# A change to a kernel

A Trainium2 kernel in Tile. Each change is traced through the code before it is run; then its result is given, and at the end why.

## The inputs

From the reference program:

~~~python
D_MODEL = 1024
BATCH = 1
SEQ = 1024
DEPTH = 1
N_META = 16
MLA_HEADS = 8
Q_LORA = 768
KV_LORA = 256
QK_NOPE = 128
QK_ROPE = 64
V_HEAD = 128
ROPE_THETA = 10000.0
Q_BLOCK = 128
NEG_INF = -1e30
SSD_INNER = 2 * D_MODEL
SSD_HEAD_DIM = 64
SSD_HEADS = SSD_INNER // SSD_HEAD_DIM
SSD_GROUPS = 4
SSD_HEADS_PER_GROUP = SSD_HEADS // SSD_GROUPS
SSD_STATE = 128
SSD_CONV = 4
SSD_CONV_DIM = SSD_INNER + 2 * SSD_GROUPS * SSD_STATE
CHUNK = 128
DT_MIN = 0.001
DT_MAX = 0.1
D_FF = 2816
FFN_CONV = 3
LN_EPS = 1e-5
RMS_EPS = 1e-6
DEEPNORM_ALPHA = (2 * DEPTH) ** 0.25
DEEPNORM_BETA = (8 * DEPTH) ** -0.25
IN_SIZES = (Q_LORA, KV_LORA, QK_ROPE, SSD_INNER, SSD_CONV_DIM, SSD_HEADS, D_MODEL, D_MODEL)
IN_COLS = sum(IN_SIZES)
kernel_name = "hybrid_mla_ssd_gated_deepnorm"
_first_inputs = setup_inputs
_narrow_inputs = setup_inputs
~~~

The reference program's inputs, by name, type and shape:

~~~text
x: float32 [1, 1024, 1024]
meta_tokens: float32 [16, 1024]
emb_ln_g: float32 [1024]
emb_ln_b: float32 [1024]
w_in: float32 [1, 1024, 8288]
q_norm_g: float32 [1, 768]
w_q_b: float32 [1, 768, 1536]
kv_norm_g: float32 [1, 256]
w_kv_b: float32 [1, 256, 2048]
w_o_attn: float32 [1, 1024, 1024]
ssd_conv_w: float32 [1, 4, 3072]
ssd_conv_b: float32 [1, 3072]
dt_bias: float32 [1, 32]
a_log: float32 [1, 32]
d_skip: float32 [1, 32]
ssd_norm_g: float32 [1, 2048]
w_o_ssd: float32 [1, 2048, 1024]
w_out: float32 [1, 1024, 1024]
ln1_g: float32 [1, 1024]
ln1_b: float32 [1, 1024]
w_up: float32 [1, 1024, 5632]
ffn_conv_w: float32 [1, 3, 5632]
ffn_conv_b: float32 [1, 5632]
w_down: float32 [1, 2816, 1024]
ln2_g: float32 [1, 1024]
ln2_b: float32 [1, 1024]
~~~

## The kernel

This version passes the check below. Parts that the changes do not touch are left out, as marked.

~~~python
from contextlib import ExitStack
import numpy as np
import concourse.bass as bass
import concourse.tile as tile
from concourse import mybir
from concourse._compat import with_exitstack
F32 = mybir.dt.float32
F32R = mybir.dt.float32r
I32 = mybir.dt.int32
AF = mybir.ActivationFunctionType
ALU = mybir.AluOpType
AX = mybir.AxisListType
P = 128
D = 1024
NMETA = 16
SEQ = 1024
T = NMETA + SEQ
KT = D // P
Q_LORA, KV_LORA, ROPE = 768, 256, 64
HEADS = 8
SSD_INNER, GROUPS, STATE, SHEADS = 2048, 4, 128, 32
DFF = 2816
NFF = DFF // P
LN_EPS, RMS_EPS = 1e-5, 1e-6
ALPHA = 2.0 ** 0.25
SCALE = (128 + 64) ** -0.5
NEG = -1e30
C0 = (0, 348, 696)
C1 = (348, 696, 1040)
E0 = (0, 344, 692)
NEED = 14
OUT0 = NMETA
S = 116
NSC = 9
QT = []
# ... lines 36 to 41 left out
O_Q, O_KV, O_PE = 0, 768, 1024
O_Z = 1088
O_X = O_Z + SSD_INNER
O_B = O_X + SSD_INNER
O_C = O_B + GROUPS * STATE
O_DT = O_C + GROUPS * STATE
O_GA = O_DT + SHEADS
O_GS = O_GA + D
B_Q, B_KV, B_DT = 0, 6, 8
B_B, B_C, B_X, B_Z, B_GA, B_GS = 9, 13, 17, 33, 49, 57
N_WIN = 65
_VC = {}
_n = 0
for _name, _w in (("emb_g", 8), ("emb_b", 8), ("q_g", 6), ("kv_g", 2), ("cw", 96), ("cb", 24),
                  ("sg", 16), ("dsk", 16), ("ln1_g", 8), ("ln1_b", 8), ("fw", 132), ("fb", 44),
                  ("dtb", 1), ("alog", 1)):
    _VC[_name] = _n
    _n += _w
NVC = _n
_CC = {}
_n = 0
for _name, _w in (("ident", 128), ("smask", 116), ("rot", 128), ("dup", 128), ("duprot", 128),
                  ("amask", 116)):
    _CC[_name] = _n
    _n += _w
NCC = _n
NCC1 = _CC["rot"]
FF_PARTS = ((0, 4), (4, 8), (8, 12), (12, 16), (16, 20), (20, 22))
G_ATT = 3
G_C = 4
G_D = 3
WPRIO = (35, 400)
FHEAD = 1
XPRIO = None
LATB = 7
EVD = 4
GSI = ((1,),(1,),(1,),(1,))
DCUT = ((0, 256), (256, 512), (512, 768), (768, 1024))
MAGIC = float(0x5F3759DF)
LOG1P = [1.0 / (2 * k + 1) for k in range(9)]
@with_exitstack
def tile_hybrid(ctx: ExitStack, tc: tile.TileContext, x, vecs, consts, cos, sin, win, wqb, wk, wv,
                woa, wos, wout, wup, wdn, wdl, ln2, out, dbg=None, stop=None):
    nc = tc.nc
    PS = bass.MemoryType.PSUM
    cp = ctx.enter_context(tc.tile_pool(name="const", bufs=1))
    wp = ctx.enter_context(tc.tile_pool(name="w", bufs=2))
    psum = {}
    def cut_psum(g):
        if psum:
            psum["s"].close()
        psum["s"] = ctx.enter_context(ExitStack())
        for k, b in (("g", g), ("c", 8 - g)):
            psum[k] = psum["s"].enter_context(tc.tile_pool(name=f"ps{k}", bufs=b, space=PS, reuse_waits="tile"))
    wprio = [WPRIO[0]]
    cut_psum(3)
    sm = ctx.enter_context(tc.tile_pool(name="sm", bufs=3))
    dr = ctx.enter_context(tc.tile_pool(name="dr", bufs=1, space=bass.MemoryType.DRAM))
    def dump(name, ap):
        if dbg is not None and name in dbg:
            nc.sync.dma_start(dbg[name], ap)
    V = cp.tile([P, NVC], F32, name="V")
    K = cp.tile([P, NCC1], F32, name="K")
    nc.scalar.dma_start(K, consts[:, :NCC1])
    nc.scalar.dma_start(V, vecs)
    ident = K[:, _CC["ident"]:_CC["ident"] + P]
    smask = K[:S, _CC["smask"]:_CC["smask"] + S]
    def vec(name, i=0, rows=P):
        return V[:rows, _VC[name] + i:_VC[name] + i + 1]
    ones = cp.tile([P, P], F32, name="ones")
    nc.vector.memset(ones, 1.0)
    hv = {}
    for nm in ("dsk", "sg"):
        hv[nm] = cp.tile([P, 16], F32, name=f"half_{nm}")
        nc.vector.tensor_scalar(hv[nm], V[:, _VC[nm]:_VC[nm] + 16], 0.5, None, ALU.mult)
    def f32(ap):
        return ap.bitcast(F32)
    def load_w(src, kt, ncol=P, wq=wp):
        with tc.high_priority(wprio[0]):
            raw = wp.tile([P, KT * P], F32, name="wraw", tag="wraw", bufs=2)
            nc.sync.dma_start(raw[:, :kt * ncol], src)
            per = 512 // ncol
            parts = -(-kt // per)
            per = -(-kt // parts)
            res = []
            for k0 in range(0, kt, per):
                n = min(per, kt - k0)
                h = wq.tile([P, 512], F32R, name="wh", tag="wh", bufs=4)
                l = wq.tile([P, 512], F32R, name="wl", tag="wl", bufs=4)
                r = raw[:, k0 * ncol:(k0 + n) * ncol]
                nc.scalar.copy(h[:, :n * ncol], r)
                nc.vector.tensor_sub(l[:, :n * ncol], r, f32(h[:, :n * ncol]))
                for j in range(n):
                    res.append((h[:, j * ncol:(j + 1) * ncol], l[:, j * ncol:(j + 1) * ncol]))
        return res
    def mm3(ps, lhs, rhs):
        n = len(lhs)
        for k in range(n):
            (ah, al), (bh, bl) = lhs[k], rhs[k]
            nc.tensor.matmul(ps, ah, bh, start=(k == 0), stop=False)
            nc.tensor.matmul(ps, al, bh, start=False, stop=False)
            nc.tensor.matmul(ps, ah, bl, start=False, stop=(k == n - 1))
    def gtile():
        return psum["g"].tile([P, 512], F32, name="g", tag="g")
    def ctile():
        return psum["c"].tile([P, 512], F32, name="c", tag="c")
    def split(H, L, src):
        nc.scalar.copy(H, src)
        nc.vector.tensor_sub(L, src, f32(H))
    def inv_root(ss, n, scale, eps):
# ... lines 152 to 156 left out
        v, r, t = (sm.tile([P, 4], F32, name=nm, tag=nm) for nm in ("iv", "ir", "it"))
# ... lines 158 to 161 left out
        for _ in range(3):
# ... lines 163 to 173 left out
    def rsqrt(r, v, t):
        nc.scalar.activation(r, v, AF.Ln)
        nc.scalar.activation(r, r, AF.Exp, scale=-0.5)
        nc.vector.tensor_mul(t, r, r)
        nc.vector.tensor_mul(t, t, v)
        nc.vector.tensor_scalar(t, t, -0.5, 1.5, ALU.mult, ALU.add)
        nc.vector.tensor_mul(r, r, t)
    def rsqrt_col(r, var, eps, v, t, w):
        nc.vector.tensor_scalar(v[:w], var, eps, None, ALU.add)
        nc.vector.tensor_scalar(r[:w].bitcast(I32), v[:w].bitcast(I32), -0.5, MAGIC, ALU.mult, ALU.add)
        nc.vector.tensor_scalar(v[:w], v[:w], -0.5, None, ALU.mult)
        for _ in range(3):
            nc.vector.scalar_tensor_tensor(t[:w], r[:w], r[:w], v[:w], ALU.mult, ALU.mult)
            nc.vector.scalar_tensor_tensor(r[:w], t[:w], 1.5, r[:w], ALU.add, ALU.mult)
    def pool(name, bufs, side=None):
        return tc.tile_pool(name=name, bufs=bufs, side=side, reuse_waits="tile")
    def dtile(name, shape):
        return dr.tile(shape, F32, name=name)
    h_d = [[dtile(f"h_d{k}_{c}", [P, 352]) for c in range(3)] for k in range(KT)]
    o_d = [dtile(f"o_d{k}", [P, T]) for k in range(HEADS - 2)]
# ... lines 194 to 197 left out
    kr_d = dtile("kr_d", [64, T])
    dt_d = dtile("dt_d", [64, T])
    cs_d = dtile("cs_d", [64, 3 * 348])
    sp = ctx.enter_context(tc.tile_pool(name="ssdc", bufs=1))
    tok = sp.tile([S, NSC, 64], F32, name="tok")
    def lo(c):
        return max(C0[c], NEED)
    h = [[None] * 3 for _ in range(KT)]
    def hs(c, t0, t1):
        return [tuple(a[:, t0 - E0[c]:t1 - E0[c]] for a in h[k][c]) for k in range(KT)]
# ... lines 208 to 215 left out
    for c in range(3):
# ... lines 217 to 219 left out
        for t0 in starts:
            xt = pa.tile([P, D], F32, name="xt", tag="xt", bufs=9)
            with tc.high_priority(XPRIO if c == 0 else None):
                nc.sync.dma_start(xt, x[t0:t0 + P])
            st = pa.tile([P, 2, 6], F32, name="st", tag="st")
            mv = pa.tile([P, 2], F32, name="mv", tag="mv", bufs=4)
            rs, ve, nw = (pa.tile([P, 1], F32, name=nm, tag=nm, bufs=4) for nm in ("rs", "ve", "nw"))
# ... lines 227 to 233 left out
        for f in range(KT):
# ... lines 235 to 237 left out
            H = py1.tile([P, 352], F32R, name="h", tag="h")
            L = py1.tile([P, 352], F32R, name="h", tag="h")
            t = p1.tile([P, 352], F32, name="ht", tag="lat", bufs=LATB)
# ... lines 241 to 249 left out
    def xtile(dt=F32R):
        return px.tile([P, 352], dt, name="a", tag="a")
# ... lines 252 to 255 left out
    def square_sum(ss, c, src, n):
        if ss[c] is None:
            ss[c] = p1.tile([P, 348], F32, name="lss", tag="lss", bufs=6)
            nc.scalar.activation(ss[c][:, :n], src, AF.Square)
        else:
            sq = p1.tile([P, 348], F32, name="lsq", tag="lsq", bufs=2)
            nc.scalar.activation(sq[:, :n], src, AF.Square)
            nc.vector.tensor_add(ss[c][:, :n], ss[c][:, :n], sq[:, :n])
    def rms_factor(r, ss, n, width):
        ps = ctile()
        nc.tensor.matmul(ps[:, :n], ones, ss[:, :n], start=True, stop=True)
        v = p1.tile([P, 348], F32, name="lv", tag="lv", bufs=1)
        nc.vector.tensor_scalar(v[:, :n], ps[:, :n], 1.0 / width, RMS_EPS, ALU.mult, ALU.add)
        rsqrt(r, v[:, :n], ss[:, :n])
    kvlat = [[None] * 3 for _ in range(2)]
    qlat = [[None] * 3 for _ in range(6)]
    kss, qss = [None] * 3, [None] * 3
    raw = {}
    def kv_latent(m, c, W):
        n = C1[c] - C0[c]
        ps = gtile()
        mm3(ps[:, :n], W, hs(c, C0[c], C1[c]))
        q = p1.tile([P, 352], F32, name="lat", tag="lat", bufs=LATB)
        nc.scalar.copy(q[:, :n], ps[:, :n])
        square_sum(kss, c, q[:, :n], n)
        raw[m, c] = q
    def kv_norm(c):
        n = C1[c] - C0[c]
        r = inv_root(kss[c], n, 1.0 / KV_LORA, RMS_EPS)
        for m in range(2):
            q = raw[m, c]
            nc.vector.scalar_tensor_tensor(q[:, :n], q[:, :n], vec("kv_g", m), r, ALU.mult, ALU.mult)
            H, L = xtile(), xtile()
            split(H[:, :n], L[:, :n], q[:, :n])
            kvlat[m][c] = (H, L)
    def dt_keys(c, W):
        n = C1[c] - C0[c]
        ps = gtile()
        mm3(ps[:, :n], W, hs(c, C0[c], C1[c]))
        k = p1.tile([P, 348], F32, name="kr", tag="kr", bufs=1)
        nc.scalar.copy(k[64:, :n], ps[64:, :n])
        nc.scalar.activation(k[:64, :n], ps[:64, :n], AF.Identity, bias=vec("dtb", 0, 64))
        nc.sync.dma_start(kr_d[:, C0[c]:C1[c]], k[64:, :n])
        nc.sync.dma_start(dt_d[:, C0[c]:C1[c]], k[:64, :n])
    def q_latent(m, c, W):
        n = C1[c] - lo(c)
        ps = gtile()
        mm3(ps[:, :n], W, hs(c, lo(c), C1[c]))
        H, L = xtile(), xtile()
        nc.scalar.activation(H[:, :n], ps[:, :n], AF.Copy, scale=vec("q_g", m))
        nc.vector.scalar_tensor_tensor(L[:, :n], ps[:, :n], vec("q_g", m), f32(H[:, :n]), ALU.mult, ALU.subtract)
        square_sum(qss, c, ps[:, :n], n)
        qlat[m][c] = (H, L)
    W = [load_w(win[b], KT, wq=q) for b, q in ((B_KV, wp), (B_KV + 1, wp), (B_DT, pw), (B_Q, pw))]
# ... lines 310 to 315 left out
    for m in range(1, 6):
        W = load_w(win[B_Q + m], KT, wq=pw if m % 2 else wp)
        for c in range(3):
            q_latent(m, c, W)
    qn_r = pq.tile([P, T], F32, name="qn_r")
# ... lines 321 to 327 left out
    p2 = eB.enter_context(pool("B2", 1))
    p2r = eB.enter_context(pool("rope", 1))
    K1 = p2r.tile([P, NCC - NCC1], F32, name="K1")
    nc.sync.dma_start(K1, consts[:, NCC1:])
    rotm, dupm, duprot, amask = (K1[a:b, _CC[nm] - NCC1:_CC[nm] - NCC1 + w] for nm, a, b, w in
                                 (("rot", 0, P, P), ("dup", 0, 64, P), ("duprot", 0, 64, P), ("amask", 0, S, S)))
    cost = p2r.tile([P, T], F32, name="cost")
    sint = p2r.tile([P, T], F32, name="sint")
    nc.sync.dma_start(cost, cos)
    nc.sync.dma_start(sint, sin)
    oh = [[None] * 3 for _ in range(HEADS)]
    ot6 = []
    def projected(name, W, lat, kt, lo_, bufs, factor=None):
        res = []
        for c in range(3):
            n = C1[c] - lo_(c)
            ps = gtile()
            mm3(ps[:, :n], W, [tuple(a[:, :n] for a in lat[k][c]) for k in range(kt)])
            H = p2.tile([P, 348], F32R, name=name, tag=name, bufs=bufs)
            L = p2.tile([P, 348], F32R, name=name, tag=name, bufs=bufs)
            src = ps[:, :n]
            if factor is not None:
                t = p2.tile([P, 348], F32, name="rt", tag="rt", bufs=2)
                nc.vector.tensor_mul(t[:, :n], src, factor[:, lo_(c):C1[c]])
                src = t[:, :n]
            split(H[:, :n], L[:, :n], src)
            res.append((H, L))
        return res
    for pr in range(HEADS // 2):
        W = load_w(wqb[HEADS + pr], 6)
        qst = [[], []]
        for c in range(3):
# ... lines 360 to 363 left out
            qr = p2.tile([P, 348], F32, name="qr", tag="qr", bufs=2)
            nc.vector.tensor_mul(qr[:, :n], ps[:, :n], qn_r[:, sl])
            rp = ctile()
            nc.tensor.matmul(rp[:, :n], rotm, qr[:, :n], start=True, stop=True)
            t = p2.tile([P, 348], F32, name="rt", tag="rt", bufs=2)
            nc.vector.tensor_mul(qr[:, :n], qr[:, :n], cost[:, sl])
            nc.vector.tensor_mul(t[:, :n], rp[:, :n], sint[:, sl])
            nc.vector.tensor_add(qr[:, :n], qr[:, :n], t[:, :n])
            for hh in range(2):
                st = p2.tile([P, 348], F32R, name="qst", tag="qst", bufs=8)
# ... lines 374 to 377 left out
        if pr == 0:
            kph = p2.tile([P, T], F32R, name="kph")
            kpl = p2.tile([P, T], F32R, name="kpl")
            for c in range(3):
                n = C1[c] - C0[c]
                sl = slice(C0[c], C1[c])
                k = p2.tile([64, 348], F32, name="krl", tag="qr", bufs=2)
                nc.sync.dma_start(k[:, :n], kr_d[:, sl])
                k1, k2 = ctile(), ctile()
                nc.tensor.matmul(k1[:, :n], dupm, k[:, :n], start=True, stop=True)
                nc.tensor.matmul(k2[:, :n], duprot, k[:, :n], start=True, stop=True)
                t = p2.tile([P, 348], F32, name="rt", tag="rt", bufs=2)
                t2 = p2.tile([P, 348], F32, name="rt", tag="rt", bufs=2)
                nc.vector.tensor_mul(t[:, :n], k1[:, :n], cost[:, sl])
                nc.vector.tensor_mul(t2[:, :n], k2[:, :n], sint[:, sl])
                nc.vector.tensor_add(t[:, :n], t[:, :n], t2[:, :n])
                split(kph[:, sl], kpl[:, sl], t[:, :n])
        W = load_w(wv[pr], 2, 256)
        vt = []
        for j in range(NSC):
# ... lines 398 to 401 left out
            v = p2.tile([S, 256], F32, name="v", tag="v", bufs=15)
            nc.scalar.copy(v[:w], ps[:w, :256])
            vt.append(v)
        for hh in range(2):
            hd = 2 * pr + hh
            kn = projected("kn", load_w(wk[hd], 2), kvlat, 2, lambda c: C0[c], 8)
            qn = projected("qn", load_w(wqb[hd], 6), qlat, 6, lo, 10, qn_r)
            if hd == HEADS - 1:
                for k in [HEADS - 2, *range(HEADS - 2)]:
                    for c in range(3):
                        n = C1[c] - lo(c)
                        if k == HEADS - 2:
                            of = ot6[c]
                        else:
                            of = p2.tile([P, 348], F32, name="of", tag="of", bufs=6)
                            nc.sync.dma_start(of[:, :n], o_d[k][:, lo(c):C1[c]])
                        H, L = xtile(), xtile()
                        split(H[:, :n], L[:, :n], of[:, :n])
                        oh[k][c] = (H[:, :n], L[:, :n])
            for c in range(3):
                a0 = lo(c)
                n = C1[c] - a0
                Pt = []
                for _, q0, m in [t for t in QT if t[0] == c]:
                    nk = q0 + m
                    o = q0 - a0
                    mx, nm, rs, al, ri = (p2.tile([P, 4], F32, name=t_, tag=t_, bufs=4) for t_ in
                                          ("mx", "nm", "rs", "al", "ri"))
                    pts, kcs = [], []
                    for z in range(c + 1):
                        kc = min(nk, C1[z]) - C0[z]
                        kx = min(max(kc + kc % 2, 256), C1[z] - C0[z])
                        s = ctile()
                        st, (qh, ql), (kh, kl) = qst[hh][c], qn[c], kn[z]
                        so = s[:m, :kx]
                        sl = slice(C0[z], C0[z] + kx)
                        a = slice(64 * hh, 64 * hh + 64)
                        nc.tensor.matmul(so, qh[:, o:o + m], kh[:, :kx], start=True, stop=False)
                        nc.tensor.matmul(so, qh[:, o:o + m], kl[:, :kx], start=False, stop=False)
                        nc.tensor.matmul(so, ql[:, o:o + m], kh[:, :kx], start=False, stop=False)
                        nc.tensor.matmul(so, st[:, o:o + m], kph[:, sl], start=False, stop=False)
                        nc.tensor.matmul(so, st[a, o:o + m], kpl[a, sl], start=False, stop=True)
                        if z == c:
                            nc.vector.tensor_add(s[:m, kc - m:kc], s[:m, kc - m:kc], amask[:m, :m])
                        nc.vector.reduce_max(mx[:m, z:z + 1], s[:m, :kc], axis=AX.X)
                        nc.vector.tensor_scalar(nm[:m, z:z + 1], mx[:m, z:z + 1], -SCALE, None, ALU.mult)
                        pt = p2.tile([P, 348], F32, name="p", tag="p", bufs=12)
                        nc.scalar.activation(pt[:m, :kc], s[:m, :kc], AF.Exp, bias=nm[:m, z:z + 1], scale=SCALE,
                                             accum_out=rs[:m, z:z + 1])
                        pts.append(pt)
                        kcs.append(kc)
                    if c:
                        nc.vector.tensor_reduce(nm[:m, 3:4], nm[:m, :c + 1], AX.X, ALU.min)
                        nc.scalar.activation(al[:m, :c + 1], mx[:m, :c + 1], AF.Exp, bias=nm[:m, 3:4], scale=SCALE)
                        nc.vector.tensor_mul(rs[:m, :c + 1], rs[:m, :c + 1], al[:m, :c + 1])
                        nc.vector.reduce_sum(ri[:m, 3:4], rs[:m, :c + 1], axis=AX.X)
                        nc.vector.reciprocal(ri[:m, 3:4], ri[:m, 3:4])
                        nc.vector.tensor_scalar(ri[:m, :c + 1], al[:m, :c + 1], ri[:m, 3:4], None, ALU.mult)
                    else:
                        nc.vector.reciprocal(ri[:m, 0:1], rs[:m, 0:1])
                    for z, kc in enumerate(kcs):
                        nc.vector.tensor_scalar(pts[z][:m, :kc], pts[z][:m, :kc], ri[:m, z:z + 1], None, ALU.mult)
                    nb = -(-nk // S)
                    full = min(nb * S, T) - C0[c]
                    if full > kc:
                        nc.gpsimd.memset(pts[c][:m, kc:full], 0.0)
                    Pt.append((pts, o, m, nb))
                ops = ctile()
                nbmax = max(t[3] for t in Pt)
                for j in range(nbmax):
                    w = min(S, T - j * S)
                    k0 = (j % 3) * S
                    vis = [t for t in Pt if t[3] > j]
                    o0 = vis[0][1]
                    tp = ctile()
                    for pts, o, m, nb in vis:
                        nc.tensor.transpose(tp[:w, o:o + m], pts[j // 3][:m, k0:k0 + w], ident[:m, :m])
                    ptt = p2.tile([S, 348], F32, name="ptt", tag="ptt", bufs=3)
                    if j % 2:
                        nc.vector.tensor_copy(ptt[:w, o0:n], tp[:w, o0:n])
                    else:
                        nc.scalar.copy(ptt[:w, o0:n], tp[:w, o0:n])
                    nc.tensor.matmul(ops[:, o0:n], vt[j][:w, hh * P:(hh + 1) * P], ptt[:w, o0:n],
                                     start=(j == 0), stop=(j == nbmax - 1))
                if hd < HEADS - 1:
                    ot = p2.tile([P, 348], F32, name="ot", tag="of", bufs=6)
                    nc.scalar.copy(ot[:, :n], ops[:, :n])
                    if hd < HEADS - 2:
                        nc.sync.dma_start(o_d[hd][:, a0:C1[c]], ot[:, :n])
                    else:
                        ot6.append(ot)
                else:
                    H, L = xtile(), xtile()
                    split(H[:, :n], L[:, :n], ops[:, :n])
                    oh[hd][c] = (H[:, :n], L[:, :n])
# ... lines 497 to 502 left out
    def ytile():
        return pyy.tile([P, 352], F32R, name="h", tag="h")
    with pool("B3", 1) as p3:
        yat = {}
        def o_proj(m):
            W = load_w(woa[m], KT)
            for c in range(3):
                n = C1[c] - lo(c)
                ps = gtile()
                mm3(ps[:, :n], W, [oh[k][c] for k in range(KT)])
                t = p3.tile([P, 348], F32, name="ya", tag="ya", bufs=12)
                nc.scalar.copy(t[:, :n], ps[:, :n])
                yat[m, c] = t
        def gate(blk, m, dst, use):
            W = load_w(win[blk + m], KT)
            for c in range(3):
                n = C1[c] - lo(c)
                ps = gtile()
                mm3(ps[:, :n], W, hs(c, lo(c), C1[c]))
                t = p3.tile([P, 348], F32, name="ga", tag="ga", bufs=4)
                nc.scalar.activation(t[:, :n], ps[:, :n], AF.Tanh, scale=0.5)
                if use is not None:
                    nc.vector.scalar_tensor_tensor(t[:, :n], t[:, :n], 1.0, use[m, c][:, :n], ALU.add, ALU.mult)
                nc.sync.dma_start(dst[m][:, lo(c):C1[c]], t[:, :n])
        def dt_chain():
            na = p3.tile([64, 1], F32, name="na")
            nc.scalar.activation(na, vec("alog", 0, 64), AF.Exp)
            nc.vector.tensor_scalar(na, na, -1.0, None, ALU.mult)
            N = 348
            for c in range(3):
                n = C1[c] - C0[c]
                xx, dt, u, w, q = (p3.tile([64, N], F32, name=nm, tag=nm) for nm in ("xx", "dt", "u", "w", "q"))
# ... lines 535 to 560 left out
        for k in range(KT):
            for c in range(3):
                n = C1[c] - E0[c]
                of = p3.tile([P, 352], F32, name="hf", tag="hf", bufs=6)
                nc.sync.dma_start(of[:, :n], h_d[k][c][:, :n])
                H, L = ytile(), ytile()
# ... lines 567 to 582 left out
    NB = 348
    cut_psum(G_C)
    with pool("G", 3, "right") as pgs, pool("C", 1) as p:
        def conv(blk, ct, tag, bufs):
            W = load_w(win[blk], KT)
            res = []
            for c in range(3):
                n = C1[c] - C0[c]
                hal = C0[c] - E0[c]
                ps = gtile()
                mm3(ps[:, :n + hal], W, hs(c, E0[c], C1[c]))
                t = p.tile([P, NB], F32, name=tag, tag=tag, bufs=bufs)
                nc.scalar.activation(t[:, :n], ps[:, hal:hal + n], AF.Identity, bias=vec("cb", ct),
                                     scale=vec("cw", 3 * 24 + ct))
                for s in (1, 2, 3):
                    l = 0 if hal else s
                    nc.vector.scalar_tensor_tensor(t[:, l:n], ps[:, hal + l - s:hal + n - s],
                                                   vec("cw", (3 - s) * 24 + ct), t[:, l:n], ALU.mult, ALU.add)
                th = p.tile([P, NB], F32, name="th", tag="th", bufs=4)
                nc.scalar.activation(th[:, :n], t[:, :n], AF.Tanh, scale=0.5)
                nc.vector.scalar_tensor_tensor(t[:, :n], th[:, :n], 1.0, t[:, :n], ALU.add, ALU.mult)
                if n < NB:
                    nc.gpsimd.memset(t[:, n:], 0.0)
                res.append(t)
            return res
        def gs_gate(m):
            W = load_w(win[B_GS + m], KT)
            for c in range(3):
                n = C1[c] - lo(c)
                ps = gtile()
                mm3(ps[:, :n], W, hs(c, lo(c), C1[c]))
                t = pgs.tile([P, 348], F32, name="ga", tag="ga")
                nc.scalar.activation(t[:, :n], ps[:, :n], AF.Tanh, scale=0.5)
                nc.sync.dma_start(ts_d[m][:, lo(c):C1[c]], t[:, :n])
        def norm_factors(g, ssq):
            for b in range(3):
                n = C1[b] - C0[b]
                off = lo(b) - C0[b]
                r = ssq[b]
                nc.scalar.copy(r[:, off:n], inv_root(r[:, off:n], n - off, 0.25 / 512, RMS_EPS))
                nc.sync.dma_start(rr_d[g][:, lo(b):C1[b]], r[:, off:n])
        ngs = 0
        late = None
        for g in range(GROUPS):
# ... lines 627 to 629 left out
            for b in range(3):
# ... lines 631 to 633 left out
                bk = p.tile([S, 3 * P], F32, name="btok", tag="btok", bufs=6)
# ... lines 635 to 640 left out
                ck = p.tile([S, NB], F32, name="cbt", tag="cbt", bufs=6)
# ... lines 642 to 646 left out
            for i in range(4):
# ... lines 648 to 650 left out
                ac = p.tile([P, 2, 3 * NB], F32, name="ac", tag="ac", bufs=2)
                nc.sync.dma_start(ac, cs_d[2 * ti:2 * ti + 2].rearrange("(o h) t -> o h t", o=1)
                                  .broadcast_to([P, 2, 3 * NB]))
                cd = p.tile([P, 2, NSC], F32, name="cd", tag="cd", bufs=2)
# ... lines 655 to 657 left out
                for b in range(3):
# ... lines 659 to 663 left out
                    xd = p.tile([S, 3, 2, 64], F32, name="xd", tag="xd", bufs=2)
# ... lines 665 to 667 left out
                    xe = p.tile([S, 3, 2, 64], F32, name="xe", tag="xe", bufs=2)
                    nst = 3 if b < 2 else 2
                    G = []
                    for hh in range(2):
                        hd = 2 * ti + hh
                        G_ = p.tile([S, NB], F32, name="G", tag="G", bufs=4)
# ... lines 674 to 691 left out
                    for k in range(nst):
                        starts.append(prev)
                        nx = p.tile([P, P], F32, name="pv", tag="pv", bufs=6)
# ... lines 695 to 710 left out
                    y = p.tile([P, NB], F32, name="y", tag="y", bufs=4)
# ... lines 712 to 723 left out
                    tz = p.tile([P, NB], F32, name="tz", tag="th", bufs=4)
# ... lines 725 to 728 left out
                    if i == 0:
                        ssq[b] = p.tile([P, NB], F32, name="ssq", tag="ssq", bufs=6)
# ... lines 731 to 746 left out
    cut_psum(G_D)
    h1 = [[None] * 3 for _ in range(KT)]
    pt = ctx.enter_context(pool("T", 16))
    def ttile(name):
        return pt.tile([P, 352], F32, name=name, tag="t")
    with pool("Dd", 1) as p:
        def ext(c):
            a0 = max(E0[c], NEED)
            return a0, C1[c] - a0, a0 - E0[c]
        yh = {}
        def load_y(c):
            a0, n, _ = ext(c)
            for g in range(GROUPS):
                rt = p.tile([P, 352], F32, name="rr", tag="rr", bufs=2)
                nc.sync.dma_start(rt[:, :n], rr_d[g][:, a0:C1[c]])
                for ti in range(4 * g, 4 * g + 4):
                    yt = p.tile([P, 352], F32, name="yl", tag="yl", bufs=3)
# ... lines 764 to 766 left out
                    H = p.tile([P, 352], F32R, name="yh", tag="yh", bufs=34)
                    L = p.tile([P, 352], F32R, name="yh", tag="yh", bufs=34)
# ... lines 769 to 785 left out
        for c in range(3):
# ... lines 787 to 789 left out
            for m in range(KT):
                W = load_w(wos[m, :, :KT * P], KT) + load_w(wos[m, :, KT * P:], KT)
                ps = gtile()
                mm3(ps[:, :n], W, [yh[k] for k in range(16)])
                t = p.tile([P, 352], F32, name="ts", tag="yl", bufs=3)
                ml = p.tile([P, 352], F32, name="ml", tag="ml", bufs=2)
# ... lines 796 to 799 left out
                H = p.tile([P, 352], F32R, name="mx", tag="mx", bufs=17)
                L = p.tile([P, 352], F32R, name="mx", tag="mx", bufs=17)
# ... lines 802 to 806 left out
            for m in range(KT):
                W = load_w(wout[m], KT)
# ... lines 809 to 811 left out
                hr = p.tile([P, 352], F32, name="hr", tag="ml", bufs=2)
# ... lines 813 to 820 left out
            for m in range(KT):
                r = rs[m]
                nc.vector.scalar_tensor_tensor(r[:, :n], r[:, :n], vec("ln1_g", m), rd, ALU.mult, ALU.mult)
                H, L = ytile(), ytile()
# ... lines 825 to 834 left out
    with pool("px2", 50) as px2, pool("E", 2) as p:
        def xtile(dt=F32R):
            return px2.tile([P, 352], dt, name="a", tag="a")
        g2 = p.tile([P, D], F32, name="g2", bufs=1)
        b2 = p.tile([P, D], F32, name="b2", bufs=1)
# ... lines 840 to 842 left out
        NF = [C1[c] - F0[c] for c in range(3)]
# ... lines 844 to 858 left out
        def glu(c, a, b):
            n = NF[c]
            nc.vector.tensor_mul(a[:, :n], a[:, :n], b[:, :n])
            H, L = xtile(), xtile()
            split(H[:, :n], L[:, :n], a[:, :n])
            return H, L
        for pi, (f0, f1) in enumerate(FF_PARTS[:-1]):
# ... lines 866 to 868 left out
            for fs, cs in ((range(f0, f0 + head), (0, 1)), (range(f0, f0 + head), (2,)), (range(f0 + head, f1), (0, 1, 2))):
                for f in fs:
                    uv = []
                    for ti in (f, f + NFF):
                        W = load_w(wup[ti], KT)
# ... lines 874 to 879 left out
            for m in range(KT):
                W = load_w(wdn[m, :, f0 * P:f1 * P], kt)
                for c in range(3):
# ... lines 883 to 885 left out
                    A = acc[m][c]
                    if pi == 0:
                        H, L = h1[m][c]
# ... lines 889 to 895 left out
        def last_down(c, dh):
            if not wd:
                for k in range(f1 - f0):
                    raw = p.tile([P, D], F32, name="wdr", tag="yt", bufs=1)
                    nc.sync.dma_start(raw, wdl[k])
                    row = []
                    for q0, q1 in DCUT:
                        H, L = ytile(), ytile()
# ... lines 904 to 907 left out
            for o, w in [(0, n % P)] + [(n % P + P * j, P) for j in range(n // P)]:
# ... lines 909 to 921 left out
                st = p.tile([P, 2, 6], F32, name="st", tag="st")
                for q in range(2):
                    nc.vector.bn_stats(st[:w, q], pss[q][:w])
                mv = p.tile([P, 4], F32, name="mv", tag="mv")
                nc.vector.bn_aggr(mv[:w, :2], st[:w].rearrange("p a b -> p (a b)"))
                rs, ve, nw = (p.tile([P, 1], F32, name=nm, tag=nm) for nm in ("rs", "ve", "nw"))
                rsqrt_col(rs, mv[:w, 1:2], LN_EPS, ve, nw, w)
                nc.vector.scalar_tensor_tensor(nw[:w], mv[:w, 0:1], -1.0, rs[:w], ALU.mult, ALU.mult)
                if c < 2:
                    yt = p.tile([P, D], F32, name="yt", tag="yt", bufs=1)
                else:
                    yt = wp.tile([P, D], F32, name="wraw", tag="wraw", bufs=2)
# ... lines 934 to 947 left out
def _blocks(w, cols, kt, ncol=P):
    b = w[:, cols].reshape(kt, P, len(cols))
    return np.ascontiguousarray(b.transpose(1, 0, 2).reshape(P, kt * len(cols)))
def _prepare(inp):
# ... lines 952 to 964 left out
    wqb = np.stack([_blocks(wq, c, 6) for c in cols])
    wkv = inp["w_kv_b"][0]
    wk = np.stack([_blocks(wkv, r(h * 256, h * 256 + 128), 2) for h in range(HEADS)])
# ... lines 968 to 970 left out
    def full(w, n, kt):
        return np.stack([_blocks(w, r(i * P, (i + 1) * P), kt) for i in range(n)])
# ... lines 973 to 979 left out
    def put(name, v):
        v = v.reshape(-1, P).T
        vecs[:, _VC[name]:_VC[name] + v.shape[1]] = v
# ... lines 983 to 994 left out
    for k, nm in (("dtb", "dt_bias"), ("alog", "a_log")):
        vecs[:64, _VC[k]] = np.concatenate([inp[nm][0], inp[nm][0]])
    ln2 = np.stack([inp["ln2_g"][0], inp["ln2_b"][0]])
    consts = np.zeros((P, NCC), np.float32)
    def cput(name, rows, v):
        consts[rows, _CC[name]:_CC[name] + v.shape[1]] = v
    eye = np.eye(P, dtype=np.float32)
    rot = np.zeros((64, 64), np.float32)
    for m in range(32):
        rot[m + 32, m] = -1.0
        rot[m, m + 32] = 1.0
    z = np.zeros((64, 64), np.float32)
    cput("ident", slice(0, P), eye)
    cput("rot", slice(0, P), np.block([[rot, z], [z, rot]]))
    cput("dup", slice(0, 64), np.concatenate([eye[:64, :64]] * 2, 1))
    cput("duprot", slice(0, 64), np.concatenate([rot, rot], 1))
# ... lines 1011 to 1014 left out
    ang = np.arange(T, dtype=np.float32)[:, None] * inv[None, :]
    ang = np.concatenate([ang] * 4, -1).T
    cos = np.ascontiguousarray(np.cos(ang).astype(np.float32))
    sin = np.ascontiguousarray(np.sin(ang).astype(np.float32))
    return {"x": np.concatenate([inp["meta_tokens"], inp["x"].reshape(SEQ, D)], 0), "vecs": vecs, "consts": consts, "cos": cos, "sin": sin, "win": win, "wqb": wqb, "wk": wk, "wv": wv,
            "woa": woa, "wos": wos, "wout": wout, "wup": wup, "wdn": wdn, "wdl": wdl, "ln2": ln2}
def kernel(**inputs):
    import concourse.bacc as _bacc
    import concourse.tile as _tile
    from concourse.bass_utils import run_bass_kernel_spmd as _run
    arrays = _prepare(inputs)
    nc = _bacc.Bacc("TRN2", target_bir_lowering=False, num_devices=1)
    aps = {k: nc.dram_tensor(k, a.shape, mybir.dt.from_np(a.dtype), kind="ExternalInput").ap() for k, a in arrays.items()}
    o = nc.dram_tensor("out", (SEQ, D), F32, kind="ExternalOutput").ap()
    with _tile.TileContext(nc) as tc:
        tile_hybrid(tc, *[aps[k] for k in arrays], o)
    r = _run(nc, [arrays], core_ids=[0])
    return r.results[0]["out"].reshape(1, SEQ, D)
~~~

## The check

Each version is built for the chip and then run in the instruction-level simulator with its race detector on. The run must end, and the outputs must be finite and agree with the reference within bounds. A version can fail by a data race, a semaphore race, a deadlock, NaN or inf, wrong values, a read of memory that it has not written, or a refusal by the build. The simulator fills memory that was never written with NaN and refuses most reads of bytes that still belong to an earlier tile. Tile gives a tile its slot at its first write; tiles of one tag take their slots in the order in which the code first writes them, while other ready work may be reordered; a deadlock over slots is found when the kernel is built.

## Change 1, to the kernel above

~~~diff
--- before.py
+++ after.py
@@ -60,16 +60,15 @@
 NVC = _n
 _CC = {}
 _n = 0
-for _name, _w in (("ident", 128), ("smask", 116), ("rot", 128), ("dup", 128), ("duprot", 128),
+for _name, _w in (("ident", 128), ("smask", 116),
                   ("amask", 116)):
     _CC[_name] = _n
     _n += _w
 NCC = _n
-NCC1 = _CC["rot"]
+NCC1 = _CC["amask"]
 FF_PARTS = ((0, 4), (4, 8), (8, 12), (12, 16), (16, 20), (20, 22))
 G_ATT = 3
-G_C = 4
-G_D = 3
+RTB = 2
 WPRIO = (35, 400)
 FHEAD = 1
 XPRIO = None
@@ -329,8 +328,7 @@
     p2r = eB.enter_context(pool("rope", 1))
     K1 = p2r.tile([P, NCC - NCC1], F32, name="K1")
     nc.sync.dma_start(K1, consts[:, NCC1:])
-    rotm, dupm, duprot, amask = (K1[a:b, _CC[nm] - NCC1:_CC[nm] - NCC1 + w] for nm, a, b, w in
-                                 (("rot", 0, P, P), ("dup", 0, 64, P), ("duprot", 0, 64, P), ("amask", 0, S, S)))
+    amask = K1[:S]
     cost = p2r.tile([P, T], F32, name="cost")
     sint = p2r.tile([P, T], F32, name="sint")
     nc.sync.dma_start(cost, cos)
@@ -347,13 +345,15 @@
             L = p2.tile([P, 348], F32R, name=name, tag=name, bufs=bufs)
             src = ps[:, :n]
             if factor is not None:
-                t = p2.tile([P, 348], F32, name="rt", tag="rt", bufs=2)
+                t = p2.tile([P, 348], F32, name="rt", tag="rt", bufs=RTB)
                 nc.vector.tensor_mul(t[:, :n], src, factor[:, lo_(c):C1[c]])
                 src = t[:, :n]
             split(H[:, :n], L[:, :n], src)
             res.append((H, L))
         return res
-    for pr in range(HEADS // 2):
+    kph = p2.tile([P, T], F32R, name="kph")
+    kpl = p2.tile([P, T], F32R, name="kpl")
+    def pair(pr):
         W = load_w(wqb[HEADS + pr], 6)
         qst = [[], []]
         for c in range(3):
@@ -363,35 +363,35 @@
             mm3(ps[:, :n], W, [tuple(a[:, :n] for a in qlat[k][c]) for k in range(6)])
             qr = p2.tile([P, 348], F32, name="qr", tag="qr", bufs=2)
             nc.vector.tensor_mul(qr[:, :n], ps[:, :n], qn_r[:, sl])
-            rp = ctile()
-            nc.tensor.matmul(rp[:, :n], rotm, qr[:, :n], start=True, stop=True)
-            t = p2.tile([P, 348], F32, name="rt", tag="rt", bufs=2)
+            t = p2.tile([P, 348], F32, name="rt", tag="rt", bufs=RTB)
+            for a in range(0, P, 32):
+                nc.sync.dma_start(t[a:a + 32, :n], qr[a ^ 32:(a ^ 32) + 32, :n])
             nc.vector.tensor_mul(qr[:, :n], qr[:, :n], cost[:, sl])
-            nc.vector.tensor_mul(t[:, :n], rp[:, :n], sint[:, sl])
+            nc.vector.tensor_mul(t[:, :n], t[:, :n], sint[:, sl])
             nc.vector.tensor_add(qr[:, :n], qr[:, :n], t[:, :n])
             for hh in range(2):
-                st = p2.tile([P, 348], F32R, name="qst", tag="qst", bufs=8)
+                st = p2.tile([P, 348], F32R, name="qst", tag="qst", bufs=7)
                 a, b = slice(64 * hh, 64 * hh + 64), slice(64 - 64 * hh, 128 - 64 * hh)
                 nc.scalar.copy(st[a, :n], qr[a, :n])
                 nc.vector.tensor_sub(st[b, :n], qr[a, :n], f32(st[a, :n]))
                 qst[hh].append(st)
         if pr == 0:
-            kph = p2.tile([P, T], F32R, name="kph")
-            kpl = p2.tile([P, T], F32R, name="kpl")
             for c in range(3):
                 n = C1[c] - C0[c]
                 sl = slice(C0[c], C1[c])
-                k = p2.tile([64, 348], F32, name="krl", tag="qr", bufs=2)
-                nc.sync.dma_start(k[:, :n], kr_d[:, sl])
-                k1, k2 = ctile(), ctile()
-                nc.tensor.matmul(k1[:, :n], dupm, k[:, :n], start=True, stop=True)
-                nc.tensor.matmul(k2[:, :n], duprot, k[:, :n], start=True, stop=True)
-                t = p2.tile([P, 348], F32, name="rt", tag="rt", bufs=2)
-                t2 = p2.tile([P, 348], F32, name="rt", tag="rt", bufs=2)
-                nc.vector.tensor_mul(t[:, :n], k1[:, :n], cost[:, sl])
-                nc.vector.tensor_mul(t2[:, :n], k2[:, :n], sint[:, sl])
+                t = p2.tile([P, 348], F32, name="krl", tag="qr", bufs=2)
+                t2 = p2.tile([P, 348], F32, name="krr", tag="rt", bufs=RTB)
+                for a in (0, 64):
+                    nc.sync.dma_start(t[a:a + 64, :n], kr_d[:, sl])
+                for a in range(0, P, 32):
+                    b = (a ^ 32) % 64
+                    nc.sync.dma_start(t2[a:a + 32, :n], kr_d[b:b + 32, sl])
+                nc.vector.tensor_mul(t[:, :n], t[:, :n], cost[:, sl])
+                nc.vector.tensor_mul(t2[:, :n], t2[:, :n], sint[:, sl])
                 nc.vector.tensor_add(t[:, :n], t[:, :n], t2[:, :n])
                 split(kph[:, sl], kpl[:, sl], t[:, :n])
+        return qst
+    def values(pr):
         W = load_w(wv[pr], 2, 256)
         vt = []
         for j in range(NSC):
@@ -402,98 +402,117 @@
             v = p2.tile([S, 256], F32, name="v", tag="v", bufs=15)
             nc.scalar.copy(v[:w], ps[:w, :256])
             vt.append(v)
-        for hh in range(2):
-            hd = 2 * pr + hh
-            kn = projected("kn", load_w(wk[hd], 2), kvlat, 2, lambda c: C0[c], 8)
-            qn = projected("qn", load_w(wqb[hd], 6), qlat, 6, lo, 10, qn_r)
-            if hd == HEADS - 1:
-                for k in [HEADS - 2, *range(HEADS - 2)]:
-                    for c in range(3):
-                        n = C1[c] - lo(c)
-                        if k == HEADS - 2:
-                            of = ot6[c]
-                        else:
-                            of = p2.tile([P, 348], F32, name="of", tag="of", bufs=6)
-                            nc.sync.dma_start(of[:, :n], o_d[k][:, lo(c):C1[c]])
-                        H, L = xtile(), xtile()
-                        split(H[:, :n], L[:, :n], of[:, :n])
-                        oh[k][c] = (H[:, :n], L[:, :n])
+        return vt
+    def scores(hd, c, qst, kn, qn):
+        hh = hd % 2
+        a0 = lo(c)
+        n = C1[c] - a0
+        Pt = []
+        for _, q0, m in [t for t in QT if t[0] == c]:
+            nk = q0 + m
+            o = q0 - a0
+            mx, nm, rs, al, ri = (p2.tile([P, 4], F32, name=t_, tag=t_, bufs=4) for t_ in
+                                  ("mx", "nm", "rs", "al", "ri"))
+            pts, kcs = [], []
+            for z in range(c + 1):
+                kc = min(nk, C1[z]) - C0[z]
+                kx = min(max(kc + kc % 2, 256), C1[z] - C0[z])
+                s = ctile()
+                st, (qh, ql), (kh, kl) = qst[hh][c], qn[c], kn[z]
+                so = s[:m, :kx]
+                sl = slice(C0[z], C0[z] + kx)
+                a = slice(64 * hh, 64 * hh + 64)
+                nc.tensor.matmul(so, qh[:, o:o + m], kh[:, :kx], start=True, stop=False)
+                nc.tensor.matmul(so, qh[:, o:o + m], kl[:, :kx], start=False, stop=False)
+                nc.tensor.matmul(so, ql[:, o:o + m], kh[:, :kx], start=False, stop=False)
+                nc.tensor.matmul(so, st[:, o:o + m], kph[:, sl], start=False, stop=False)
+                nc.tensor.matmul(so, st[a, o:o + m], kpl[a, sl], start=False, stop=True)
+                if z == c:
+                    nc.vector.tensor_add(s[:m, kc - m:kc], s[:m, kc - m:kc], amask[:m, :m])
+                nc.vector.reduce_max(mx[:m, z:z + 1], s[:m, :kc], axis=AX.X)
+                nc.vector.tensor_scalar(nm[:m, z:z + 1], mx[:m, z:z + 1], -SCALE, None, ALU.mult)
+                pt = p2.tile([P, 348], F32, name="p", tag="p", bufs=15)
+                nc.scalar.activation(pt[:m, :kc], s[:m, :kc], AF.Exp, bias=nm[:m, z:z + 1], scale=SCALE,
+                                     accum_out=rs[:m, z:z + 1])
+                pts.append(pt)
+                kcs.append(kc)
+            if c:
+                nc.vector.tensor_reduce(nm[:m, 3:4], nm[:m, :c + 1], AX.X, ALU.min)
+                nc.scalar.activation(al[:m, :c + 1], mx[:m, :c + 1], AF.Exp, bias=nm[:m, 3:4], scale=SCALE)
+                nc.vector.tensor_mul(rs[:m, :c + 1], rs[:m, :c + 1], al[:m, :c + 1])
+                nc.vector.reduce_sum(ri[:m, 3:4], rs[:m, :c + 1], axis=AX.X)
+                nc.vector.reciprocal(ri[:m, 3:4], ri[:m, 3:4])
+                nc.vector.tensor_scalar(ri[:m, :c + 1], al[:m, :c + 1], ri[:m, 3:4], None, ALU.mult)
+            else:
+                nc.vector.reciprocal(ri[:m, 0:1], rs[:m, 0:1])
+            for z, kc in enumerate(kcs):
+                nc.vector.tensor_scalar(pts[z][:m, :kc], pts[z][:m, :kc], ri[:m, z:z + 1], None, ALU.mult)
+            nb = -(-nk // S)
+            full = min(nb * S, T) - C0[c]
+            if full > kc:
+                nc.gpsimd.memset(pts[c][:m, kc:full], 0.0)
+            Pt.append((pts, o, m, nb))
+        return Pt
+    def weighted(hd, c, Pt, vt):
+        hh = hd % 2
+        a0 = lo(c)
+        n = C1[c] - a0
+        ops = ctile()
+        nbmax = max(t[3] for t in Pt)
+        for j in range(nbmax):
+            w = min(S, T - j * S)
+            k0 = (j % 3) * S
+            vis = [t for t in Pt if t[3] > j]
+            o0 = vis[0][1]
+            tp = ctile()
+            for pts, o, m, nb in vis:
+                nc.tensor.transpose(tp[:w, o:o + m], pts[j // 3][:m, k0:k0 + w], ident[:m, :m])
+            ptt = p2.tile([S, 348], F32, name="ptt", tag="ptt", bufs=3)
+            if j % 2:
+                nc.vector.tensor_copy(ptt[:w, o0:n], tp[:w, o0:n])
+            else:
+                nc.scalar.copy(ptt[:w, o0:n], tp[:w, o0:n])
+            nc.tensor.matmul(ops[:, o0:n], vt[j][:w, hh * P:(hh + 1) * P], ptt[:w, o0:n],
+                             start=(j == 0), stop=(j == nbmax - 1))
+        if hd < HEADS - 1:
+            ot = p2.tile([P, 348], F32, name="ot", tag="of", bufs=4)
+            nc.scalar.copy(ot[:, :n], ops[:, :n])
+            if hd < HEADS - 2:
+                nc.sync.dma_start(o_d[hd][:, a0:C1[c]], ot[:, :n])
+            else:
+                ot6.append(ot)
+        else:
+            H, L = xtile(), xtile()
+            split(H[:, :n], L[:, :n], ops[:, :n])
+            oh[hd][c] = (H[:, :n], L[:, :n])
+    def others():
+        for k in [HEADS - 2, *range(HEADS - 2)]:
             for c in range(3):
-                a0 = lo(c)
-                n = C1[c] - a0
-                Pt = []
-                for _, q0, m in [t for t in QT if t[0] == c]:
-                    nk = q0 + m
-                    o = q0 - a0
-                    mx, nm, rs, al, ri = (p2.tile([P, 4], F32, name=t_, tag=t_, bufs=4) for t_ in
-                                          ("mx", "nm", "rs", "al", "ri"))
-                    pts, kcs = [], []
-                    for z in range(c + 1):
-                        kc = min(nk, C1[z]) - C0[z]
-                        kx = min(max(kc + kc % 2, 256), C1[z] - C0[z])
-                        s = ctile()
-                        st, (qh, ql), (kh, kl) = qst[hh][c], qn[c], kn[z]
-                        so = s[:m, :kx]
-                        sl = slice(C0[z], C0[z] + kx)
-                        a = slice(64 * hh, 64 * hh + 64)
-                        nc.tensor.matmul(so, qh[:, o:o + m], kh[:, :kx], start=True, stop=False)
-                        nc.tensor.matmul(so, qh[:, o:o + m], kl[:, :kx], start=False, stop=False)
-                        nc.tensor.matmul(so, ql[:, o:o + m], kh[:, :kx], start=False, stop=False)
-                        nc.tensor.matmul(so, st[:, o:o + m], kph[:, sl], start=False, stop=False)
-                        nc.tensor.matmul(so, st[a, o:o + m], kpl[a, sl], start=False, stop=True)
-                        if z == c:
-                            nc.vector.tensor_add(s[:m, kc - m:kc], s[:m, kc - m:kc], amask[:m, :m])
-                        nc.vector.reduce_max(mx[:m, z:z + 1], s[:m, :kc], axis=AX.X)
-                        nc.vector.tensor_scalar(nm[:m, z:z + 1], mx[:m, z:z + 1], -SCALE, None, ALU.mult)
-                        pt = p2.tile([P, 348], F32, name="p", tag="p", bufs=12)
-                        nc.scalar.activation(pt[:m, :kc], s[:m, :kc], AF.Exp, bias=nm[:m, z:z + 1], scale=SCALE,
-                                             accum_out=rs[:m, z:z + 1])
-                        pts.append(pt)
-                        kcs.append(kc)
-                    if c:
-                        nc.vector.tensor_reduce(nm[:m, 3:4], nm[:m, :c + 1], AX.X, ALU.min)
-                        nc.scalar.activation(al[:m, :c + 1], mx[:m, :c + 1], AF.Exp, bias=nm[:m, 3:4], scale=SCALE)
-                        nc.vector.tensor_mul(rs[:m, :c + 1], rs[:m, :c + 1], al[:m, :c + 1])
-                        nc.vector.reduce_sum(ri[:m, 3:4], rs[:m, :c + 1], axis=AX.X)
-                        nc.vector.reciprocal(ri[:m, 3:4], ri[:m, 3:4])
-                        nc.vector.tensor_scalar(ri[:m, :c + 1], al[:m, :c + 1], ri[:m, 3:4], None, ALU.mult)
-                    else:
-                        nc.vector.reciprocal(ri[:m, 0:1], rs[:m, 0:1])
-                    for z, kc in enumerate(kcs):
-                        nc.vector.tensor_scalar(pts[z][:m, :kc], pts[z][:m, :kc], ri[:m, z:z + 1], None, ALU.mult)
-                    nb = -(-nk // S)
-                    full = min(nb * S, T) - C0[c]
-                    if full > kc:
-                        nc.gpsimd.memset(pts[c][:m, kc:full], 0.0)
-                    Pt.append((pts, o, m, nb))
-                ops = ctile()
-                nbmax = max(t[3] for t in Pt)
-                for j in range(nbmax):
-                    w = min(S, T - j * S)
-                    k0 = (j % 3) * S
-                    vis = [t for t in Pt if t[3] > j]
-                    o0 = vis[0][1]
-                    tp = ctile()
-                    for pts, o, m, nb in vis:
-                        nc.tensor.transpose(tp[:w, o:o + m], pts[j // 3][:m, k0:k0 + w], ident[:m, :m])
-                    ptt = p2.tile([S, 348], F32, name="ptt", tag="ptt", bufs=3)
-                    if j % 2:
-                        nc.vector.tensor_copy(ptt[:w, o0:n], tp[:w, o0:n])
-                    else:
-                        nc.scalar.copy(ptt[:w, o0:n], tp[:w, o0:n])
-                    nc.tensor.matmul(ops[:, o0:n], vt[j][:w, hh * P:(hh + 1) * P], ptt[:w, o0:n],
-                                     start=(j == 0), stop=(j == nbmax - 1))
-                if hd < HEADS - 1:
-                    ot = p2.tile([P, 348], F32, name="ot", tag="of", bufs=6)
-                    nc.scalar.copy(ot[:, :n], ops[:, :n])
-                    if hd < HEADS - 2:
-                        nc.sync.dma_start(o_d[hd][:, a0:C1[c]], ot[:, :n])
-                    else:
-                        ot6.append(ot)
+                n = C1[c] - lo(c)
+                if k == HEADS - 2:
+                    of = ot6[c]
                 else:
-                    H, L = xtile(), xtile()
-                    split(H[:, :n], L[:, :n], ops[:, :n])
-                    oh[hd][c] = (H[:, :n], L[:, :n])
+                    of = p2.tile([P, 348], F32, name="of", tag="of", bufs=4)
+                    nc.sync.dma_start(of[:, :n], o_d[k][:, lo(c):C1[c]])
+                H, L = xtile(), xtile()
+                split(H[:, :n], L[:, :n], of[:, :n])
+                oh[k][c] = (H[:, :n], L[:, :n])
+    last = None
+    for hd in range(HEADS):
+        if hd % 2 == 0:
+            qst = pair(hd // 2)
+        kn = projected("kn", load_w(wk[hd], 2), kvlat, 2, lambda c: C0[c], 8)
+        qn = projected("qn", load_w(wqb[hd], 6), qlat, 6, lo, 10, qn_r)
+        for c in range(3):
+            Pt = scores(hd, c, qst, kn, qn)
+            if last:
+                weighted(*last)
+                if last[:2] == (HEADS - 2, 2):
+                    others()
+            if c == 0 and hd % 2 == 0:
+                vt = values(hd // 2)
+            last = (hd, c, Pt, vt)
+    weighted(*last)
     eB.close()
     wprio[0] = WPRIO[1]
     if stop == "B":
@@ -581,7 +600,6 @@
     if stop == "B3":
         return
     NB = 348
-    cut_psum(G_C)
     with pool("G", 3, "right") as pgs, pool("C", 1) as p:
         def conv(blk, ct, tag, bufs):
             W = load_w(win[blk], KT)
@@ -744,7 +762,6 @@
             ngs += 1
     if stop == "C":
         return
-    cut_psum(G_D)
     h1 = [[None] * 3 for _ in range(KT)]
     pt = ctx.enter_context(pool("T", 16))
     def ttile(name):
@@ -999,15 +1016,7 @@
     def cput(name, rows, v):
         consts[rows, _CC[name]:_CC[name] + v.shape[1]] = v
     eye = np.eye(P, dtype=np.float32)
-    rot = np.zeros((64, 64), np.float32)
-    for m in range(32):
-        rot[m + 32, m] = -1.0
-        rot[m, m + 32] = 1.0
-    z = np.zeros((64, 64), np.float32)
     cput("ident", slice(0, P), eye)
-    cput("rot", slice(0, P), np.block([[rot, z], [z, rot]]))
-    cput("dup", slice(0, 64), np.concatenate([eye[:64, :64]] * 2, 1))
-    cput("duprot", slice(0, 64), np.concatenate([rot, rot], 1))
     i = np.arange(S)
     cput("amask", slice(0, S), np.where(i[None, :] > i[:, None], NEG, 0.0).astype(np.float32))
     cput("smask", slice(0, S), np.where(i[:, None] > i[None, :], 0.0, 0.25).astype(np.float32))
@@ -1015,7 +1024,8 @@
     ang = np.arange(T, dtype=np.float32)[:, None] * inv[None, :]
     ang = np.concatenate([ang] * 4, -1).T
     cos = np.ascontiguousarray(np.cos(ang).astype(np.float32))
-    sin = np.ascontiguousarray(np.sin(ang).astype(np.float32))
+    sgn = np.where(np.arange(P) % ROPE < ROPE // 2, -1.0, 1.0).astype(np.float32)[:, None]
+    sin = np.ascontiguousarray(np.sin(ang).astype(np.float32) * sgn)
     return {"x": np.concatenate([inp["meta_tokens"], inp["x"].reshape(SEQ, D)], 0), "vecs": vecs, "consts": consts, "cos": cos, "sin": sin, "win": win, "wqb": wqb, "wk": wk, "wv": wv,
             "woa": woa, "wos": wos, "wout": wout, "wup": wup, "wdn": wdn, "wdl": wdl, "ln2": ln2}
 def kernel(**inputs):
~~~

### Trace

1. The diff, in order.
- Constants: `rot`, `dup`, `duprot` leave `_CC`; `NCC1 = _CC["amask"]`; `RTB = 2` appears, `G_C` and `G_D` go.
- Attention: `amask = K1[:S]`, and the rotation matmuls become partition-moving DMAs into tag `rt`. `kph`/`kpl` are named before the loop. Bufs: `qst` 8 to 7, `p` 12 to 15, `of` 6 to 4.
- The pair loop becomes `pair`, `values`, `scores`, `weighted`, `others`, with `weighted` one chunk late.
- `cut_psum(G_C)` and `cut_psum(G_D)` go, so the banks stay 3 `g` and 5 `c`.
- Host: the rotation matrices go, and `sin` gets a sign.

2. Constant columns. Now ident is 0..127, smask 128..243, amask 244..359. `NCC` = 360 and `NCC1` = 244, so `K` is [128, 244] as before. `K1` is [128, 116], filled by `consts[:, 244:]`, 116 columns. `amask[:m, :m]` reads `K1[:m, :m]` with m at most 116. `cput("amask", slice(0, S), ...)` writes those columns. The deleted host names `rot` and `z` have no printed reader left.

3. Does the DMA swap equal the old matmul? The old output row m (below 32) was -qr[m+32], and row m+32 was qr[m], repeated for rows 64..127. The new `t[a:a + 32]` takes `qr[a ^ 32 ...]`: 0 from 32, 32 from 0, 64 from 96, 96 from 64. `sgn` is -1 where p % 64 < 32, so t*sint is -qr[m+32]*sin in the lower half and +qr[m]*sin in the upper. The values match. `sint` is read only in these two rope places.

4. Keys. `t[a:a + 64]` for a = 0, 64 takes all of `kr_d`, as `dup` did. For `t2`, b = 32, 0, 96 % 64 = 32, 64 % 64 = 0: the same swap in both halves. All 128 rows and n columns (348, 348, 344) of both are written before the muls. The product is then added and split into `kph[:, sl]`, covering 0..1040 before any score reads it.

5. Ordering around those DMAs. `qr` is read by four DMAs and then overwritten by `tensor_mul(qr, qr, cost)`. The Trainium skill's page on DMA says that only the full completion count shows a DMA has landed. These are ordinary accesses to pool tiles outside any critical section, so the write to `qr` depends on all four readers and `tensor_mul(t, t, sint)` on all four writers; the scheduler emits those waits. `kr_d` is a tracked DRAM tile written by `dt_keys`. The DMAs step partitions only in dim 0, and source and destination are fp32, so the sync queue may carry them.

6. Engine rules for the new operands: `tensor_mul(t, t, sint)` has two SBUF inputs starting at partition 0, one quadrant. The key version is the same. Fewer PSUM operands are used than before.

7. Tag `p`, 15 slots: can it starve? `scores(hd, c)` comes before `weighted` of the previous chunk. A chunk has 348, 348 or 344 keys; queries from `lo(c)` number 334, 348, 344, and m cannot exceed 116 by `amask`. Three query tiles per chunk give 3, 6, 9 `p` tiles. Trips: (0,0) holds 3; (0,1) adds 6 for 9; after `weighted(0,0)` 6 stay; (0,2) adds 9 for 15, exactly the slots. After `weighted(0,1)` 9 stay; (1,0) adds 3 for 12. The last, (7,2), again peaks at 15. The `QT` lines are left out; a fourth query tile in chunk 2 would need more, but the cover of 3 x 116 needs none.

8. Tag `qst`, 7 slots, 6 tiles per pair. `pair(1)` takes the seventh slot, and its second tile waits on the oldest tile of pair 0. All readers of pair 0 are in `scores(1, 2)` or earlier, already traced before `pair(1)`; the pending `weighted(1, 2)` reads no `qst`. The wait points backwards.

9. `kn` 8 slots and `qn` 10 slots, 6 each per head: the next head's projections come after `scores(hd, 2)`, so the old ones have no later reader. The `mx`..`ri` group lives only inside one query tile.

10. `v`, 15 slots, 9 per pair. Does `values(1)` at hd = 2, c = 0 block on tiles that `weighted` still needs? The code runs `weighted(*last)`, which is (1, 2), first and calls `values` after. Pair 0 then has no later reader. The tuple stored next carries the new `vt`, while (1, 2) carried the old one: right values for each head.

11. `of`, 4 slots. Head 6 puts three tiles in `ot6`, the third in `weighted(6, 2)` at hd = 7, c = 0. `others()` follows at once and reads k = 6 first. Its next loaded `of` uses the fourth slot, then slots already split. The `o_d[k]` stores of heads 0..5 all come before.

12. Tag `a` in `others`: `kvlat` and `qlat` hold 12 + 36 = 48. Their last readers are `values(3)` at hd = 6 and `projected` for hd = 7, both before `others()`. The 42 new tiles and then 6 from head 7 follow in the old order.

13. PSUM. `scores` needs one `c` bank at a time per z; `weighted` holds `ops` and rotates `tp`, with five banks. Each `scores` call has read its `s` tiles by its own end, so none is held into `weighted`. Each `ops` and `tp` tile opens with start in its own bank, as a transpose or `start=(j == 0)`. In phase C, `conv` and `gs_gate` hold one `g` at a time, so 3 banks suffice; `c` grows from 4 to 5. Phase C's other users are partly left out. Phase D keeps 3 and 5.

14. Stale bytes: `full` and the memset of `pts[c][:m, kc:full]` sit in `scores`, before the delayed transposes. Earlier z tiles are written over all 348 columns. Transposes read columns k0..k0+w only, inside these.

15. Space in `p2` and the rope pool: `p` +4224, `qst` -1408, `of` -2816, `K1` -1536: -1536 bytes a partition.

16. Weighing: no fault found in arithmetic, lifetime, space or order. The riskiest place is tag `p`, at exactly 15 live tiles, closed by `weighted` freeing six before the next chunk's first write. Next comes the loss of one `g` bank in phase C, partly unprinted. The forecast is a pass.

Verdict before the run: it passes the check (chance of passing: 86 in 100).

### Result

The version passed the check.

## Why change 1 passed

A near version deadlocked:

~~~text
DeadlockException: Deadlock detected!
Tile v_3213 (needed by I-3214, InstTensorCopy from kernel.py::401) is waiting for a slot of tag 'v' (without tag= or offset=, a tile's tag is its name) of pool 'B2' (bufs=15); all of that tag's slots are held by v_1921, v_1930, v_1939, v_1948, v_1957, v_1966, v_1975, v_1984, v_1993, v_3159, v_3168, v_3177, v_3186, v_3195, v_3204.
Tile g_3239 (needed by I-3240, InstMatmult from kernel.py::140) is waiting for a slot of tag 'g' (without tag= or offset=, a tile's tag is its name) of pool 'psg' (bufs=3); all of that tag's slots are held by g_3206, g_3215, g_3224.
[cut]
~~~

From that version to this one:

~~~diff
--- before.py
+++ after.py
@@ -391,4 +391,6 @@
                 nc.vector.tensor_add(t[:, :n], t[:, :n], t2[:, :n])
                 split(kph[:, sl], kpl[:, sl], t[:, :n])
+        return qst
+    def values(pr):
         W = load_w(wv[pr], 2, 256)
         vt = []
@@ -401,5 +403,5 @@
             nc.scalar.copy(v[:w], ps[:w, :256])
             vt.append(v)
-        return qst, vt
+        return vt
     def scores(hd, c, qst, kn, qn):
         hh = hd % 2
@@ -499,5 +501,5 @@
     for hd in range(HEADS):
         if hd % 2 == 0:
-            qst, vt = pair(hd // 2)
+            qst = pair(hd // 2)
         kn = projected("kn", load_w(wk[hd], 2), kvlat, 2, lambda c: C0[c], 8)
         qn = projected("qn", load_w(wqb[hd], 6), qlat, 6, lo, 10, qn_r)
@@ -508,4 +510,6 @@
                 if last[:2] == (HEADS - 2, 2):
                     others()
+            if c == 0 and hd % 2 == 0:
+                vt = values(hd // 2)
             last = (hd, c, Pt, vt)
     weighted(*last)
~~~

The easiest place to break is tag `v`: 15 slots, nine tiles per pair, and `weighted` now runs one chunk late. At `hd` 2 and `c` 0 the pending `weighted(1, 2)` still reads all nine of pair 0's tiles, and 9 + 9 = 18 exceeds 15. The passing version calls `vt = values(hd // 2)` only after `weighted(*last)`, so the old nine have had their last reader in code order, and `last` still carried the old `vt`.

The near version filled `vt` inside `pair`, ahead of that reader. Its message shows the result: nine older `v` tiles plus v_3159 to v_3204 (six) hold all slots, and v_3213, the seventh new one, waits. The `g` banks g_3206, g_3215 and g_3224 likely hold the products for the last three `v` tiles, so g_3239, likely for `kn`, waits too. The `kn` projection feeds `scores(2, 0)`, whose `c` tiles are written before those of `weighted(1, 2)`, and that call alone would free the old `v`. That closes the cycle.

The deciding rule, that tiles of one tag are first written in code order, is the one stated with the check. The slot counts come from the code and the message.

On a chip. No chip run of this version is shown, and a pass in the simulator leaves that open.

The trace in hindsight. The forecast was right. Step 10 decided it: it asked whether `values(1)` blocks on tiles `weighted` still needs and closed it by the call order, the very lines in which the near version differs. It did not write the sum 9 + 9 = 18 against 15, and step 16 ranked tag `p` as riskiest instead. Recounted, `p` does peak at 6 + 9 = 15. Step 7 rested on the left-out `QT` lines and step 13 partly on unprinted parts of phase C; the pass settles that 15 `p` slots and three `g` banks suffice at build. Step 12 took the unprinted size of tag `a`'s pool on trust, which the pass also covers.

To carry over. When a consumer is delayed by one stage, count each tag's live tiles at the turn where the producer refills it, and check that the old tiles' last reader is written before the first new tile that needs their slots.
